# A change to a kernel

A Trainium2 kernel in raw Bass. Each change is traced through the code before it is run; then its result is given, and at the end why.

## The inputs

From the reference program:

~~~python
D_MODEL = 1024
BATCH = 1
SEQ = 1024
DEPTH = 1
D_MIX = D_MODEL
D_SSM = D_MIX // 2
SSM_GROUP = 16
N_SSM_GROUPS = D_SSM // SSM_GROUP
SSM_STATE = 64
N_DIR = 2
DT_MIN = 1e-3
DT_MAX = 1e-1
N_HEADS = 8
QK_NOPE_DIM = 64
QK_ROPE_DIM = 32
V_HEAD_DIM = 64
D_ATTN = N_HEADS * V_HEAD_DIM
Q_LORA_RANK = 256
KV_LORA_RANK = 128
ROPE_THETA = 10000.0
Q_BLOCK = 128
D_IN = D_SSM + Q_LORA_RANK + KV_LORA_RANK + QK_ROPE_DIM
N_EXPERTS = 64
TOP_K = 6
N_EXPERT_GROUPS = 8
TOPK_GROUPS = 4
D_EXPERT = 256
N_SHARED = 1
ROUTED_SCALE = 2.5
EXPERT_BLOCK = 128
DEEPNORM_ALPHA = (2 * DEPTH) ** 0.25
DEEPNORM_BETA = (8 * DEPTH) ** -0.25
LN_EPS = 1e-5
RMS_EPS = 1e-6
kernel_name = "hybrid_s5_mla_moe_deepnorm_encoder"
~~~

The reference program's inputs, by name, type and shape:

~~~text
x: float32 [1, 1024, 1024]
w_in: float32 [1, 1024, 928]
lam_re: float32 [1, 2, 32, 64]
lam_im: float32 [1, 2, 32, 64]
log_dt: float32 [1, 2, 32]
b_re: float32 [1, 2, 32, 64, 16]
b_im: float32 [1, 2, 32, 64, 16]
c_re: float32 [1, 2, 32, 16, 64]
c_im: float32 [1, 2, 32, 16, 64]
d_skip: float32 [1, 512]
w_glu: float32 [1, 512, 512]
b_glu: float32 [1, 512]
q_norm_g: float32 [1, 256]
w_uq: float32 [1, 256, 768]
kv_norm_g: float32 [1, 128]
w_ukv: float32 [1, 128, 1024]
w_o: float32 [1, 1024, 1024]
ln1_g: float32 [1, 1024]
ln1_b: float32 [1, 1024]
w_router: float32 [1, 1024, 64]
router_bias: float32 [1, 64]
we_gate: float32 [1, 64, 1024, 256]
we_up: float32 [1, 64, 1024, 256]
we_down: float32 [1, 64, 256, 1024]
ws_gate: float32 [1, 1024, 256]
ws_up: float32 [1, 1024, 256]
ws_down: float32 [1, 256, 1024]
ln2_g: float32 [1, 1024]
ln2_b: float32 [1, 1024]
~~~

## The kernel

This version passes the check below. Parts that the changes do not touch are left out, as marked.

~~~python
import math
from contextlib import ExitStack
import concourse.bass as bass
from concourse import mybir
f32 = mybir.dt.float32
i32 = mybir.dt.int32
u32 = mybir.dt.uint32
ALU = mybir.AluOpType
ACT = mybir.ActivationFunctionType
AX = mybir.AxisListType
P = 128
D = 1024
SEQ = 1024
T = 8
# ... lines 15 to 19 left out
CH = 16
# ... lines 21 to 23 left out
HEADS = 8
# ... lines 25 to 113 left out
def persistent(nc, ctx, k):
# ... lines 115 to 130 left out
    k.part = const[:, C_PART:C_PART + 1]
# ... lines 132 to 149 left out
def base_phases(nc, dve, k, ch, i, turns):
    sin = base_tables(k)[i][1]
    n = sin.shape[2]
    for d in range(2):
        steps = ((k.chunk[:, 0:FINE], k.chunk[:, ::FINE]), (k.chunkr[:, NC - FINE:], k.chunkr[:, FINE - 1::FINE]))[d][i]
        w = [P, G, n]
        last = nc.vector.tensor_tensor(sin[:, d * G:(d + 1) * G, :], turns[:, d * G:(d + 1) * G].unsqueeze(2).to_broadcast(w),
                                       steps.unsqueeze(1).to_broadcast(w), ALU.mult)
    ch.link(last)
    rounded = k.x[:, 0, 0:2 * G * n].rearrange("p (g n) -> p g n", n=n)
    ch.link(nc.vector.tensor_scalar(rounded, sin, ROUND, -ROUND, ALU.add, ALU.add))
    nc.vector.tensor_tensor(sin, sin, rounded, ALU.subtract).then_inc(k.ph_done, 1)
    dve.wait_ge(k.ph_done, i + 1)
def base_sines(nc, act, k, i):
    cos, sin = base_tables(k)[i]
    act.wait_ge(k.ph_done, i + 1)
    nc.scalar.activation(cos, sin, ACT.Abs).then_inc(k.abs_done, 1)
    act.wait_ge(k.abs_done, i + 1)
    nc.scalar.activation(sin, sin, ACT.Sin, scale=k.sgn2pi)
    nc.scalar.activation(cos, cos, ACT.Sin, scale=-6.2831850, bias=k.half_pi).then_inc(k.base_done, 1)
# ... lines 170 to 192 left out
def project(nc, k, block):
    DG = 2 * G
# ... lines 195 to 197 left out
    with ExitStack() as ctx:
# ... lines 199 to 218 left out
        u_done, u_read, scaled, c_turned, cT_read, own = sem("u_done"), sem("u_read"), sem("scaled"), sem("c_turned"), sem("cT_read"), sem("own")
# ... lines 220 to 229 left out
        prm = sb("prm", [P, 6, DG], f32)
# ... lines 231 to 237 left out
        p_p = p_x[:, 0, 0:4, :].rearrange("p k t -> p (k t)")
# ... lines 239 to 242 left out
        k.u_read, k.c_turned, k.cT_read = u_read, c_turned, cT_read
        @block.sync
        def _(sp):
# ... lines 246 to 272 left out
            for m in range(4):
                sp.wait_ge(u_read, 2 * m + 2)
                sp.dma_start(k.u_d[m * P:(m + 1) * P, :], uT[:, m, :]).then_inc(k.u_out, 16)
        @block.tensor
        def _(pe):
# ... lines 278 to 287 left out
            def turn_c(t):
                pe.wait_ge(scaled, t + 1)
                if t >= 2:
                    pe.wait_ge(cT_read, t - 1)
# ... lines 292 to 311 left out
            for n in range(8):
                m, half = n // 2, n % 2
                if n == 3:
                    pe.wait_ge(par_done, 1)
                    for i in range(6):
                        last = nc.tensor.transpose(p_p[:, i * DG:(i + 1) * DG], par[:, i, :], k.ident[0:DG, 0:DG])
# ... lines 318 to 328 left out
                if n >= 2:
                    pe.wait_ge(u_read, n - 1)
                for kk in range(KD):
                    last = nc.tensor.matmul(p_u[:, n % 2, :], w[:, kk, m * P:(m + 1) * P], xT[:, kk, half * 512:(half + 1) * 512],
                                            start=(kk == 0), stop=(kk == KD - 1))
                last.then_inc(u_done, 1)
            for t in range(T - 2, T):
                turn_c(t)
        @block.scalar
        def _(act):
            for t in range(T):
                act.wait_ge(x_turned, 2 * t + 2)
                nc.scalar.activation(xT[:, 4:8, t * P:(t + 1) * P], p_x[:, t % 2, 4:8, :], ACT.Copy).then_inc(xT_act, 1)
            act.wait_ge(lam_in, 80)
            nc.scalar.activation(dt[:, 1:2], dt[:, 0:1], ACT.Exp).then_inc(dt_done, 1)
            for t in range(T):
                act.wait_ge(c_read, t + 1)
                if t:
                    act.wait_ge(sq_done, 2 * t)
                nc.scalar.activation(sq[:, :], c[:, t, 0:Q_RANK], ACT.Square, accum_out=ssq[:, 0, t:t + 1]).then_inc(sq_done, 1)
                act.wait_ge(sq_done, 2 * t + 1)
                nc.scalar.activation(sq[:, 0:KV_RANK], c[:, t, Q_RANK:Q_RANK + KV_RANK], ACT.Square,
                                     accum_out=ssq[:, 1, t:t + 1]).then_inc(sq_done, 1)
            act.wait_ge(lr_done, 1)
            act.wait_ge(dt_done, 1)
            nc.scalar.activation(mag[:, :], lr[:, :], ACT.Exp, scale=dt[:, 1:2]).then_inc(mag_done, 1)
            act.wait_ge(ang_done, 1)
            nc.scalar.activation(cs[:, :, :], tmp[:, :, :], ACT.Sin).then_inc(cs_done, 1)
            act.wait_ge(ms_done, 1)
            nc.scalar.activation(rms[:, :, :], ms[:, :, :], ACT.Sqrt).then_inc(rms_done, 1)
            for n in range(8):
# ... lines 360 to 367 stand in the diff
            pool.wait_ge(k.base_done, 2)
            tables(nc, Chain(pool, own_t), k, 0)
        @block.vector
        def _(dve):
            ch = Chain(dve, own)
            tt, ts_, stt = nc.vector.tensor_tensor, nc.vector.tensor_scalar, nc.vector.scalar_tensor_tensor
            def keep_c(t):
                dve.wait_ge(c_done, t + 1)
                nc.vector.tensor_copy(c[:, t, 0:NCV], p_c[:, t % 2, 0:NCV]).then_inc(c_read, 1)
            for t in range(T):
                dve.wait_ge(x_turned, 2 * t + 1)
                nc.vector.tensor_copy(xT[:, 0:4, t * P:(t + 1) * P], p_x[:, t % 2, 0:4, :]).then_inc(xT_dve, 1)
                if t:
                    keep_c(t - 1)
            keep_c(T - 1)
            dve.wait_ge(lam_in, 80)
            ts_(lr[:, :], lr[:, :], -1e-4, None, ALU.min).then_inc(lr_done, 1)
            dve.wait_ge(dt_done, 1)
            dve.wait_ge(lr_done, 1)
            ch.link(ts_(th[:, :], li[:, :], dt[:, 1:2], None, ALU.mult))
            ch.link(ts_(turns[:, :], th[:, :], 1.0 / TWO_PI, ROUND, ALU.mult, ALU.add))
            ch.link(ts_(turns[:, :], turns[:, :], -ROUND, None, ALU.add))
            ch.link(stt(th[:, :], turns[:, :], -C1, th[:, :], ALU.mult, ALU.add))
            ch.link(stt(th[:, :], turns[:, :], -C2, th[:, :], ALU.mult, ALU.add))
            ch.link(ts_(th[:, :], th[:, :], PI, -PI, ALU.min, ALU.max))
            nc.vector.tensor_copy(tmp[:, 0, :], th[:, :])
            ch.link(stt(tmp[:, 1, :], th[:, :], -1.0, th[:, :], ALU.mult, ALU.max))
            ts_(tmp[:, 1, :], tmp[:, 1, :], -1.0, math.pi / 2, ALU.mult, ALU.add).then_inc(ang_done, 1)
# ... lines 396 to 436 left out
            dve.wait_ge(par_turned, 1)
            ch.link(nc.vector.tensor_copy(prm[:, :, :], p_p[:, 0:6 * DG].rearrange("p (i g) -> p i g", i=6)))
            dve.sem_inc(prm_kept, 1)
            nc.vector.tensor_copy(k.m8[:, :], prm[:, 5, :])
            dve.wait_ge(b_in, 64)
            wide = [P, DG, CH]
            krb, kib = prm[:, 2, :].unsqueeze(2).to_broadcast(wide), prm[:, 3, :].unsqueeze(2).to_broadcast(wide)
            ch.link(ts_(b2[:, :, :], b2[:, :, :], k.sgn, -1.0, ALU.mult, ALU.mult))
            tt(ba[:, :, :], b1[:, :, :], krb, ALU.mult)
            ch.link(tt(bb[:, :, :], b2[:, :, :], kib, ALU.mult))
            ch.link(tt(k.b1[:, :, :], ba[:, :, :], bb[:, :, :], ALU.add))
            tt(ba[:, :, :], b2[:, :, :], krb, ALU.mult)
            ch.link(tt(bb[:, :, :], b1[:, :, :], kib, ALU.mult))
            ch.link(tt(k.b2[:, :, :], ba[:, :, :], bb[:, :, :], ALU.subtract))
            nc.vector.memset(k.pw[:, 0, :, 0:1], 1.0)
            nc.vector.memset(k.pw[:, 1, :, 0:1], 0.0)
            nc.vector.tensor_copy(k.pw[:, 0, :, 1], prm[:, 0, :])
            ch.link(nc.vector.tensor_copy(k.pw[:, 1, :, 1], prm[:, 1, :]))
            for m in (1, 2, 4):
                w = [P, DG, m]
                re, im = k.pw[:, 0, :, 1:1 + m], k.pw[:, 1, :, 1:1 + m]
                sr, si = k.pw[:, 0, :, m:m + 1].to_broadcast(w), k.pw[:, 1, :, m:m + 1].to_broadcast(w)
                tt(pt[:, 0, :, 0:m], re, sr, ALU.mult)
                tt(pt[:, 1, :, 0:m], im, si, ALU.mult)
                tt(pt[:, 2, :, 0:m], re, si, ALU.mult)
                ch.link(tt(pt[:, 3, :, 0:m], im, sr, ALU.mult))
                tt(k.pw[:, 0, :, 1 + m:1 + 2 * m], pt[:, 0, :, 0:m], pt[:, 1, :, 0:m], ALU.subtract)
# ... lines 464 to 469 stand in the diff
            nc.vector.tensor_copy(k.c2[:, :, :], ci)
            ts_(k.e1[:, :, :], cr, k.sgn, None, ALU.mult)
            dve.wait_ge(g_in, 48)
            for t in range(T):
                cols = slice(t * P, (t + 1) * P)
                dve.wait_ge(c_turned, t + 1)
                nc.vector.tensor_scalar(k.cqT[:, 0, cols], p_c[:, t % 2, 0:P], gq[:, 0:1], None, ALU.mult)
                nc.vector.tensor_scalar(k.cqT[:, 1, cols], p_c[:, t % 2, P:2 * P], gq[:, 1:2], None, ALU.mult)
                nc.vector.tensor_scalar(k.ckvT[:, cols], p_c[:, t % 2, 2 * P:3 * P], gkv[:, 0:1], None, ALU.mult)
# ... lines 479 to 486 stand in the diff
    return nc.scalar.activation(k.glu_a[m], k.glu_a[m], ACT.Sigmoid, scale=GELU * CUBE)
def gelu_product(nc, k, m):
    return nc.vector.tensor_tensor(k.glu_s[m], k.glu_s[m], k.glu_a[m], ALU.mult)
def attend_and_scan(nc, k, block):
    SCALE = DQ ** -0.5
    GB = 4
    NG = 2 * GB
    S = T + 1
    NPAIR = T // 2
    with ExitStack() as ctx:
        sb, ps, sem = makers(nc, ctx, "att", k.held)
        wq, wkv, w_in = k.wq, k.wkv, k.head_in
        qT = sb("qT", [P, 2, SEQ], f32)
        v = sb("v", [P, 2, T, DV], f32)
        nmax = sb("nmax", [P, 2], f32)
        total = sb("total", [P, T], f32)
        rtotal = sb("rtotal", [P, 2, 2], f32)
        pr = sb("pr", [P, 2, SEQ], f32)
        prT = sb("prT", [P, 2, T, P], f32)
        oh = sb("oh", [P, P], f32)
        U = k.ring_a[:, :].rearrange("p (g n) -> p g n", g=G)
        vs = sb("vs", [P, NG, T, CH], f32)
        bs = sb("bs", [P, 2, NG, CH], f32)
        ed = sb("ed", [P, 2, NG, S, CH], f32)
        vsT = sb("vsT", [P, NG, P], f32)
        ysb = sb("ysb", [P, GB, NC], f32)
        ka = sb("ka", [CH, GB, 2 * T - 1, CH], f32)
        kd = sb("kd", [CH, GB, CH], f32)
        kt = sb("kt", [P, GB, T * CH], f32)
        ra = sb("ra", [P, 2, GB, NC], f32)
        cross = sb("cross", [P, GB, S, CH], f32)
        gr = sb("gr", [P, GB, NC], f32)
        gc = sb("gc", [P, NG, NC + 1], f32)
        skip = sb("skip", [P, 4], f32)
        rb = cross[:, :, :, :].rearrange("p g s c -> p (g s c)")[:, 0:GB * NC].rearrange("p (g n) -> p g n", g=GB)
        pool_cross = k.x[:, 0, 0:GB * S * CH].rearrange("p (g s c) -> p g s c", g=GB, s=S)
        p_s = ps("p_s", [P, 2, SEQ])
        p_t = ps("p_t", [P, T, P])
        p_o = ps("p_o", [P, 512])
        p_p = ps("p_p", [P, 512])
        banks = [p_s[:, 0, half * 512:(half + 1) * 512] for half in range(2)]
        quarters = p_p[:, :].rearrange("p (r n) -> p r n", r=GB)
        kT = k.kT
        part_done, part_kept, q_nope = sem("part_done"), sem("part_kept"), sem("q_nope")
        scored, topped, probs, p_turned, pT_kept = sem("scored"), sem("topped"), sem("probs"), sem("p_turned"), sem("pT_kept")
        o_done, oh_kept, o_turned, o_read, own = sem("o_done"), sem("oh_kept"), sem("o_turned"), sem("o_read"), sem("own")
        u_in, y_out, kt_in = [sem(f"u_in{i}") for i in range(2)], sem("y_out"), sem("kt_in")
        vs_done, vs_turned, vsT_kept, ed_done = sem("vs_done"), sem("vs_turned"), sem("vsT_kept"), sem("ed_done")
        k_done, k_kept, ka_done = sem("k_done"), sem("k_kept"), sem("ka_done")
        v_done, v_read, g_done, y_done, y_kept, own_s = sem("v_done"), sem("v_read"), sem("g_done"), sem("y_done"), sem("y_kept"), sem("own_s")
        skip_done, cubed, squared, own_p, yu_in = sem("skip_done"), sem("cubed"), sem("squared"), sem("own_p"), [sem(f"yu_in{m}") for m in range(4)]
        w_glu_in, skip_in = sem("w_glu_in"), sem("skip_in")
# ... lines 539 to 545 stand in the diff
            ch.link(eng.tensor_tensor(other[:, :, 0:n, :], pi.unsqueeze(3).to_broadcast(w), y.unsqueeze(2).to_broadcast(w), ALU.mult))
            return eng.tensor_tensor(out, out, other[:, :, 0:n, :], op)
        def inputs(eng, ch, other, b, d):
            dg = slice(b * GB + d * G, (b + 1) * GB + d * G)
            pw = k.pb[:, :, dg, 1:S] if d == 0 else k.pw[:, :, dg, 0:T]
            combine(eng, ch, vs[:, d * GB:(d + 1) * GB], other, pw[:, 0], pw[:, 1], k.b1[:, dg, :], k.b2[:, dg, :], ALU.add, T).then_inc(vs_done, 1)
            ch.eng.wait_ge(vs_done, b * 2 + d + 1)
        def edge(eng, ch, other, b, d):
            dg, own_rows = slice(b * GB + d * G, (b + 1) * GB + d * G), slice(d * GB, (d + 1) * GB)
            pw = (k.pw, k.pb)[d][:, :, dg, :]
            eng.tensor_copy(bs[:, b % 2, own_rows, :], k.b1[:, dg, :])
            combine(eng, ch, ed[:, b % 2, own_rows], other, pw[:, 0], pw[:, 1], k.e1[:, dg, :], k.c2[:, dg, :], ALU.subtract, S).then_inc(ed_done, 1)
# ... lines 558 to 568 stand in the diff
            sp.sem_inc(y_out, 1)
            uv = k.u_d.rearrange("(g c) (j n) -> j c g n", c=CH, j=T)
            yv = k.ys_d.rearrange("(g c) (j n) -> j c g n", c=CH, j=T)
            sp.wait_ge(k.u_out, 16 * 4)
            sp.wait_ge(k.u_read, 8)
            sp.wait_ge(k.c_turned, T)
            sp.wait_ge(k.cT_read, T)
            for i, (first, end) in enumerate(((0, 2 * GB), (2 * GB, G))):
                for j in range(T):
                    sp.dma_start(U[j * CH:(j + 1) * CH, first:end, :], uv[j][:, first:end, :]).then_inc(u_in[i], 16)
            with sp.Fori(0, HEADS // 2 - 1) as hh:
                for u in range(2):
# ... lines 581 to 593 stand in the diff
            sp.wait_ge(y_out, 16 * T * (HEADS - 2) + 1)
# ... lines 595 to 603 stand in the diff
            sp.wait_ge(skip_in, 16 * 8)
# ... lines 605 to 617 stand in the diff
                if b >= 2:
                    pool.wait_ge(g_done, 2 * (b - 1))
                tables(nc, ch, k, b)
        @block.tensor
        def _(pe):
            def scores(h, u, t):
                for half in range(2):
                    last = nc.tensor.matmul(p_s[:, t % 2, half * 512:(half + 1) * 512], qT[:, u, t * P:(t + 1) * P],
                                            kT[:, u, half * 512:(half + 1) * 512], start=True, stop=True)
                last.then_inc(scored, 1)
            def part(h, u, i, p_p=p_p):
                what = PARTS[i]
                if what == "q":
                    for kk in range(2):
                        last = nc.tensor.matmul(p_p[:, :], wq[:, u, kk, :], k.cqT[:, kk, i * 512:(i + 1) * 512],
                                                start=(kk == 0), stop=(kk == 1))
                elif what == "k":
                    for half in range(2):
                        last = nc.tensor.matmul(p_p[half * NOPE:(half + 1) * NOPE, :], wkv[:, u, 0:NOPE],
                                                k.ckvT[:, half * 512:(half + 1) * 512], start=True, stop=True)
                else:
                    for t in range(T):
                        last = nc.tensor.matmul(p_p[:, t * DV:(t + 1) * DV], k.ckvT[:, t * P:(t + 1) * P], wkv[:, u, NOPE:],
                                                start=True, stop=True)
                last.then_inc(part_done, 1)
            def turn_vs(b, d):
                pe.wait_ge(vs_done, b * 2 + d + 1)
                for r in range(GB):
                    last = nc.tensor.transpose(quarters[:, r, :], vs[:, d * GB + r].rearrange("p j c -> p (j c)"), k.ident)
                last.then_inc(vs_turned, 1)
            def kernels(b, u, d):
                pe.wait_ge(ed_done, b * 2 + 2 - d)
                for r in range(GB):
                    last = nc.tensor.matmul(p_p[QD * r:QD * r + CH, 0:P], bs[:, u, d * GB + r, :],
                                            ed[:, u, d * GB + r, d:d + T, :].rearrange("p j c -> p (j c)"), start=True, stop=True)
                last.then_inc(k_done, 1)
            def effects(b, d):
                pe.wait_ge(u_in[d], 16 * T)
                for r in range(GB):
                    last = nc.tensor.matmul(quarters[:, r, :], vsT[:, d * GB + r, :],
                                            U[:, bass.ds(b * GB + r, 1), :].rearrange("p a n -> p (a n)"), start=True, stop=True)
                last.then_inc(v_done, 1)
            def outputs(b, u):
                pe.wait_ge(kt_in, b * 16 * T + 16 * T)
                pe.wait_ge(g_done, b * 2 + 2)
                for r in range(GB):
                    out = quarters[:, r, :]
                    nc.tensor.matmul(out, kt[:, r, :], U[:, bass.ds(b * GB + r, 1), :].rearrange("p a n -> p (a n)"), start=True, stop=False)
                    for d in range(2):
                        gd = d * GB + r
                        last = nc.tensor.matmul(out, ed[:, u, gd, 1 - d:1 - d + T, :].rearrange("p j c -> p (j c)"), gc[:, gd, d:d + NC],
                                                start=False, stop=(d == 1))
                last.then_inc(y_done, 1)
            def turn_pair(pair):
                pe.wait_ge(oh_kept, pair + 1)
                nc.tensor.transpose(p_o[:, 256:256 + P], oh[:, :], k.ident).then_inc(o_turned, 1)
            def between(hh, u, t, following):
                h = hh * 2 + u
                kept = h * NP + NP
                if t == 0:
                    pe.wait_ge(vsT_kept, h * 2 + 2)
                    effects(h, 0)
                if t == 1:
# ... lines 681 to 718 stand in the diff
                    n, pair = h * T + t, h * NPAIR + t // 2
                    pe.wait_ge(probs, n + 1)
                    if t + 2 < T:
                        scores(h, u, t + 2)
                    elif following:
                        if t + 2 == T:
                            pe.wait_ge(part_kept, h * NP + 2 * NP - 1)
                        scores(h + 1, 1 - u, t + 2 - T)
                    if t and t % 2 == 0:
                        turn_pair(pair - 1)
                    if t % 2:
                        pe.wait_ge(pT_kept, n * 2)
                    for half in range(2):
                        for r in range(4):
                            j = half * 4 + r
                            last = nc.tensor.transpose(p_t[:, j, :], pr[:, t % 2, j * P:(j + 1) * P], k.ident)
                        last.then_inc(p_turned, 1)
                    between(hh, u, t, following)
                    if t % 2:
                        pe.wait_ge(pT_kept, n * 2 + 2)
                        if t == 1:
                            pe.wait_ge(part_kept, h * NP + NP)
                        pe.wait_ge(o_read, pair + 1)
                        for j in range(T):
                            for s in range(2):
# ... lines 744 to 750 stand in the diff
            pe.wait_ge(k.cT_read, 4)
            part(0, 0, 0, banks[0])
            pe.wait_ge(k.cT_read, T)
            part(0, 0, 1, p_p)
            part(0, 0, 2, banks[1])
            part(0, 0, 3, p_o)
            pe.wait_ge(part_kept, NP)
            for t in range(2):
                scores(0, 0, t)
            for d in range(2):
                if d:
                    pe.wait_ge(vsT_kept, d)
                turn_vs(0, d)
            with pe.Fori(0, HEADS // 2 - 1) as hh:
                for u in range(2):
                    head(hh, u, True)
            head(HEADS // 2 - 1, 0, True)
            head(HEADS // 2 - 1, 1, False)
        @block.scalar
        def _(act):
            def keep_part(h, u, i, p_p=p_p):
                what = PARTS[i]
                act.wait_ge(part_done, h * NP + (i + 1))
                if what == "q":
                    nc.scalar.activation(qT[0:NOPE, u, i * 512:(i + 1) * 512], p_p[0:NOPE, :], ACT.Copy, scale=SCALE).then_inc(q_nope, 1)
                elif what == "k":
                    nc.scalar.activation(kT[0:NOPE, u, 0:512], p_p[0:NOPE, :], ACT.Copy)
                    nc.scalar.activation(kT[0:NOPE, u, 512:SEQ], p_p[NOPE:2 * NOPE, :], ACT.Copy).then_inc(part_kept, 1)
                else:
                    nc.scalar.activation(v[:, u].rearrange("p t n -> p (t n)"), p_p[:, :], ACT.Copy).then_inc(part_kept, 1)
# ... lines 781 to 784 left out
            def keep_vsT(b, d):
                act.wait_ge(vs_turned, b * 2 + d + 1)
                nc.scalar.activation(vsT[:, d * GB:(d + 1) * GB, :], quarters, ACT.Copy).then_inc(vsT_kept, 1)
            def keep_kernels(b, d):
                act.wait_ge(k_done, b * 2 + 2 - d)
                for r in range(GB):
                    got = p_p[QD * r:QD * r + CH, 0:P].rearrange("c (l d) -> c l d", d=CH)
                    if d:
                        last = nc.scalar.activation(ka[:, r, 0:T, :], got, ACT.Copy)
                    else:
                        nc.scalar.activation(kd[:, r, :], got[:, 0, :], ACT.Copy)
                        last = nc.scalar.activation(ka[:, r, T:, :], got[:, 1:, :], ACT.Copy)
                last.then_inc(k_kept, 1)
            def keep_outputs(b):
                act.wait_ge(y_out, b * 16 * T + 1)
                act.wait_ge(y_done, b + 1)
                nc.scalar.activation(ysb[:, :, :], quarters, ACT.Copy).then_inc(y_kept, 1)
            def keep_pair(pair):
                act.wait_ge(o_done, pair + 1)
                nc.scalar.activation(oh[:, :], p_o[:, 0:P], ACT.Copy).then_inc(oh_kept, 1)
            def square(m):
                act.wait_ge(skip_done, m + 1)
                nc.scalar.activation(k.glu_a[m], k.glu_s[m], ACT.Square).then_inc(squared, 1)
            def head(hh, u, following):
                h = hh * 2 + u
                for t in range(T):
                    n, pair = h * T + t, h * NPAIR + t // 2
                    if following or t + 1 < T:
                        exponent(n + 1, (t + 1) % T)
# ... lines 814 to 835 stand in the diff
            act.wait_ge(k.cT_read, T)
            for i, bank in enumerate((banks[0], p_p, banks[1], p_o)):
                keep_part(0, 0, i, bank)
            exponent(0, 0)
            for d in range(2):
                keep_vsT(0, d)
            with act.Fori(0, HEADS // 2 - 1) as hh:
                for u in range(2):
                    head(hh, u, True)
            head(HEADS // 2 - 1, 0, True)
            head(HEADS // 2 - 1, 1, False)
            act.wait_ge(cubed, 1)
            gelu_sigmoid(nc, k, 0)
        @block.vector
        def _(dve):
            tt = nc.vector.tensor_tensor
            def keep_rope(h, u, i, p_p=p_p):
                cols = slice(i * 512, (i + 1) * 512)
                dve.wait_ge(q_nope, h * 2 + i + 1)
                nc.vector.scalar_tensor_tensor(qT[NOPE:P, u, cols], p_p[NOPE:P, :], SCALE, k.rope[NOPE:P, cols],
                                               ALU.mult, ALU.mult).then_inc(part_kept, 1)
            def top(n, t):
                dve.wait_ge(scored, n + 1)
                nc.vector.tensor_reduce(nmax[:, t % 2:t % 2 + 1], p_s[:, t % 2, :], AX.X, ALU.max, negate=True).then_inc(topped, 1)
            def finish(ch, h, i):
                dve.wait_ge(o_turned, h * NPAIR + i + 1)
                ch.link(nc.vector.reciprocal(rtotal[:, i % 2, :], total[:, 2 * i:2 * i + 2]))
                for s in range(2):
# ... lines 864 to 869 left out
            def unturn(ch, b, u, d):
# ... lines 871 to 876 left out
                dve.sem_inc(v_read, 1)
                ch.link(tt(ra[:, d], ra[:, d], rb, ALU.subtract))
            def scan(ch, b, d):
                for r in range(GB):
                    decay = k.m8[:, bass.ds(b * GB + d * G + r, 1)].to_broadcast([P, NC])
                    src, out = ra[:, d, r, :], gr[:, r, :]
                    if d:
                        src, out = src[:, ::-1], out[:, ::-1]
                    last = nc.vector.tensor_tensor_scan(out, decay, src, 0.0, ALU.mult, ALU.add)
                ch.link(last)
            def turn(ch, b, u, d):
                own_rows, off = slice(d * GB, (d + 1) * GB), 1 - d
                out = gc[:, own_rows, off:off + NC]
                tt(out, gr[:, :, :], k.cos_t[u][:, own_rows, :], ALU.mult)
                crossed(ch, gr, k.sin_t[u][:, own_rows, :])
                tt(out, out, rb, ALU.add).then_inc(g_done, 1)
                dve.wait_ge(g_done, b * 2 + d + 1)
            def add_kernels(b):
                dve.wait_ge(k_kept, b * 2 + 2)
                tt(ka[:, :, T - 1, :], ka[:, :, T - 1, :], kd[:, :, :], ALU.add).then_inc(ka_done, 1)
            def skipped(m):
                y = k.glu_s[m]
                dve.wait_ge(yu_in[m], 32)
                if m == 0:
                    dve.wait_ge(skip_in, 16 * 8)
                nc.vector.scalar_tensor_tensor(y, k.glu_a[m], skip[:, m:m + 1], y, ALU.mult, ALU.add).then_inc(skip_done, 1)
            def cube(m):
                dve.wait_ge(squared, m + 1)
                gelu_cube(nc, k, m).then_inc(cubed, 1)
            def head(hh, u, following):
                h = hh * 2 + u
# ... lines 908 to 915 stand in the diff
                        unturn(chs, h, u, t)
                    if t and t % 2 == 0:
                        finish(ch, h, t // 2 - 1)
# ... lines 919 to 929 stand in the diff
                    if following and t == 5:
                        turn(chs, h, u, 1)
                    if not following:
                        if t in (4, 5, 6):
                            skipped(t - 4)
                        if t in (6, 7):
                            cube(t - 6)
                finish(ch, h, NPAIR - 1)
                assert ch.n == NPAIR, ch.n
                assert chs.n == STATE_LINKS, chs.n
                if not following:
                    cube(2)
                    skipped(3)
            dve.wait_ge(k.c_turned, T)
            dve.wait_ge(k.u_read, 8)
            dve.wait_ge(k.cT_read, T)
            nc.vector.memset(gc[:, 0:GB, 0:1], 0.0)
            nc.vector.memset(gc[:, GB:NG, NC:NC + 1], 0.0)
# ... lines 948 to 962 stand in the diff
                    head(hh, u, True)
            head(HEADS // 2 - 1, 0, True)
            head(HEADS // 2 - 1, 1, False)
def shared_gate_up(nc, k, n, part, sums):
    half, f = n // KF, n % KF
    for kk in range(KD):
        last = nc.tensor.matmul(sums[:, part * 512:(part + 1) * 512], k.ws_gu[:, kk, part * F + f * P:part * F + (f + 1) * P],
                                k.x1T[:, kk, half * 512:(half + 1) * 512], start=(kk == 0), stop=(kk == KD - 1))
    return last
def load_gate_up(eng, k, slot, expert):
    one = bass.ds(expert, 1)
    for part, w in enumerate((k.we_gate, k.we_up)):
        eng.dma_start(k.moe_gu[slot][:, part, :], w[0].rearrange("e (p k) f -> e p (k f)", k=KD)[one].rearrange("e p w -> (e p) w")).then_inc(k.gu_in[slot], 16)
def load_down(eng, k, slot, expert):
    eng.dma_start(k.moe_dn[slot][:, :], k.we_down[0].rearrange("e (p k) n -> e p (k n)", k=KF)[bass.ds(expert, 1)].rearrange("e p w -> (e p) w")).then_inc(k.dn_in[slot], 16)
def load_expert(eng, k, slot, expert):
    load_gate_up(eng, k, slot, expert)
    load_down(eng, k, slot, expert)
def mix_norm_route(nc, k):
    with ExitStack() as ctx:
        sb, ps, sem = makers(nc, ctx, "mix", k.held)
        w_o = k.mix_w
        w_r = sb("w_r", [P, KD, N_EXPERTS], f32)
        r_bias = sb("r_bias", [P, N_EXPERTS], f32)
        g1 = sb("g1", [P, D], f32)
        b1 = sb("b1", [P, D], f32)
        oT = sb("oT", [P, 2, 4, P], f32)
# ... lines 990 to 1045 left out
        def _(sp):
# ... lines 1047 to 1055 left out
            for part in range(BLOCKS // P):
                sp.dma_start(k.slot_d[part * P * P:(part + 1) * P * P, :].rearrange("(b s) o -> b (s o)", s=P),
# ... lines 1058 to 1096 left out
        def _(pe):
# ... lines 1098 to 1167 left out
            def shared(n, part):
# ... lines 1169 to 1172 left out
                last = shared_gate_up(nc, k, n, part, p_m[:, n % 2, :])
                if part:
# ... lines 1175 to 1193 left out
            for n in range(2, 4):
                for part in range(2):
                    shared(n, part)
# ... lines 1197 to 1248 left out
        def _(dve):
# ... lines 1250 to 1357 left out
            ch.link(nc.vector.tensor_scalar(le[:, :], over_end[:, :], k.part, None, ALU.is_le))
# ... lines 1359 to 1362 left out
            ch.link(nc.vector.scalar_tensor_tensor(where[:, 2:3], where[:, 2:3], -1.0, k.part, ALU.mult, ALU.add))
# ... lines 1364 to 1780 left out
def kernel(**inputs):
# ... lines 1782 to 1786 left out
    for name in _INS:
        a = _np.ascontiguousarray(inputs[name])
# ... lines 1789 to 1797 left out
~~~

## The check

Each version is built for the chip and then run in the instruction-level simulator with its race detector on. The run must end, and the outputs must be finite and agree with the reference within bounds. A version can fail by a data race, a semaphore race, a deadlock, NaN or inf, wrong values, a read of memory that it has not written, or a refusal by the build. The simulator fills memory that was never written with NaN and refuses most reads of bytes that still belong to an earlier tile.

## Change 1, to the kernel above

~~~diff
--- before.py
+++ after.py
@@ -360,8 +360,8 @@
                 m, half = n // 2, n % 2
                 act.wait_ge(u_done, n + 1)
                 nc.scalar.activation(uT[:, m, half * 512:(half + 1) * 512], p_u[:, n % 2, :], ACT.Copy).then_inc(u_read, 1)
-                if n >= 6:
-                    base_sines(nc, act, k, n - 6)
+                if n in (5, 6):
+                    base_sines(nc, act, k, n - 5)
         @block.gpsimd
         def _(pool):
             pool.wait_ge(x_turned, 2 * T)
@@ -464,6 +464,8 @@
                 ch.link(tt(k.pw[:, 1, :, 1 + m:1 + 2 * m], pt[:, 2, :, 0:m], pt[:, 3, :, 0:m], ALU.add))
             for i in range(2):
                 ch.link(nc.vector.tensor_copy(k.pb[:, i, :, :], k.pw[:, i, :, ::-1]))
+            for i in range(2):
+                base_phases(nc, dve, k, ch, i, prm[:, 4, :])
             dve.wait_ge(cm_turned, 1)
             cr = p_x[:, 0].rearrange("p a (g c) -> p (a g) c", c=CH)
             ci = p_x[:, 1].rearrange("p a (g c) -> p (a g) c", c=CH)
@@ -479,8 +481,6 @@
                 for u in range(2):
                     last = nc.vector.tensor_copy(k.kT[NOPE:P, u, cols], p_c[NOPE:P, t % 2, 3 * P:4 * P])
                 last.then_inc(cT_read, 1)
-                if t in (1, 3):
-                    base_phases(nc, dve, k, ch, t // 2, prm[:, 4, :])
 def gelu_cube(nc, k, m):
     return nc.vector.scalar_tensor_tensor(k.glu_a[m], k.glu_a[m], 1.0 / CUBE, k.glu_s[m], ALU.add, ALU.mult)
 def gelu_sigmoid(nc, k, m):
@@ -539,7 +539,7 @@
         PARTS = ("q", "q", "k", "v")
         NP = len(PARTS)
         STATE_LINKS = 2 * 4
-        FIRST = 4
+        FIRST = 2
         def combine(eng, ch, out, other, pr, pi, x, y, op, n):
             w = [P, GB, n, CH]
             eng.tensor_tensor(out, pr.unsqueeze(3).to_broadcast(w), x.unsqueeze(2).to_broadcast(w), ALU.mult)
@@ -558,11 +558,12 @@
             ch.eng.wait_ge(ed_done, b * 2 + 2 - d)
         @block.sync
         def _(sp):
-            def batch(b):
+            def send_kernels(b):
                 sp.wait_ge(ka_done, b + 1)
                 for j in range(T):
                     sp.dma_start(kt[j * CH:(j + 1) * CH, :, :],
                                  ka[:, :, T - 1 - j:2 * T - 1 - j, :].rearrange("c g l d -> c g (l d)")).then_inc(kt_in, 16)
+            def send_outputs(b):
                 sp.wait_ge(y_kept, b + 1)
                 for j in range(T):
                     sp.dma_start(yv[j][:, bass.ds(b * GB, GB), :], ysb[j * CH:(j + 1) * CH, :, :]).then_inc(y_out, 16)
@@ -581,13 +582,15 @@
                     h = hh * 2 + u
                     sp.wait_ge(part_done, h * NP + NP)
                     load_heads(sp, k, h + 2, u)
-                    batch(h)
+                    send_kernels(h)
+                    send_outputs(h)
             sp.dma_start(k.glu_w[:, :, :], k.w_glu[0].rearrange("(k p) n -> p k n", p=P)).then_inc(w_glu_in, 16)
             for m in range(4):
                 rows = slice(m * P, (m + 1) * P)
                 sp.dma_start(skip[:, m:m + 1], k.d_skip[0, rows].rearrange("(p o) -> p o", o=1)).then_inc(skip_in, 16)
                 sp.dma_start(k.glu_b[:, m:m + 1], k.b_glu[0, rows].rearrange("(p o) -> p o", o=1)).then_inc(skip_in, 16)
-            batch(HEADS - 2)
+            send_kernels(HEADS - 2)
+            send_outputs(HEADS - 2)
             sp.wait_ge(k.tab_made, HEADS)
             for m in range(4):
                 sp.dma_start(k.glu_a[m], k.u_d[m * P:(m + 1) * P, :]).then_inc(yu_in[m], 16)
@@ -595,9 +598,10 @@
             sp.wait_ge(g_done, 2 * (HEADS - 1))
             for m in range(2):
                 sp.dma_start(k.glu_s[m], k.ys_d[m * P:(m + 1) * P, :]).then_inc(yu_in[m], 16)
+            send_kernels(HEADS - 1)
             sp.wait_ge(g_done, 2 * HEADS)
             sp.dma_start(k.glu_s[2], k.ys_d[2 * P:3 * P, :]).then_inc(yu_in[2], 16)
-            batch(HEADS - 1)
+            send_outputs(HEADS - 1)
             sp.wait_ge(y_out, 16 * T * HEADS + 1)
             sp.dma_start(k.glu_s[3], k.ys_d[3 * P:4 * P, :]).then_inc(yu_in[3], 16)
             sp.wait_ge(w_glu_in, 16)
@@ -605,13 +609,14 @@
         @block.gpsimd
         def _(pool):
             ch = Chain(pool, own_p)
+            pool.wait_ge(vs_done, 1)
+            for d in (1, 0):
+                edge(nc.gpsimd, ch, pool_cross, 0, d)
             for b in range(1, HEADS):
                 for d in range(2):
                     pool.wait_ge(vs_turned, 2 * (b - 1) + d + 1)
                     inputs(nc.gpsimd, ch, pool_cross, b, d)
-                if b == 1:
-                    pool.wait_ge(ed_done, 2)
-                else:
+                if b >= 2:
                     pool.wait_ge(y_done, b - 1)
                 for d in (1, 0):
                     edge(nc.gpsimd, ch, pool_cross, b, d)
@@ -681,38 +686,39 @@
                     pe.wait_ge(v_read, h * 2 + 1)
                     effects(h, 1)
                 if t == 2:
+                    pe.wait_ge(v_read, h * 2 + 2)
+                    kernels(h, u, 1)
+                if t == 3:
                     pe.wait_ge(k_kept, h * 2 + 1)
                     kernels(h, u, 0)
+                if t == 4 and following:
+                    pe.wait_ge(part_kept, kept + 1)
+                    part(h + 1, 1 - u, 1)
+                if t == 5 and following:
+                    pe.wait_ge(part_kept, kept + 2)
+                    part(h + 1, 1 - u, 2)
+                if t == 5 and not following:
+                    pe.wait_ge(k_kept, h * 2 + 2)
+                    outputs(h, u)
+                if t == 6 and following:
+                    pe.wait_ge(part_kept, kept + NP)
+                    outputs(h, u)
+                if t == 7 and following:
+                    pe.wait_ge(y_kept, h + 1)
+                    turn_vs(h + 1, 0)
+            def behind(hh, u, t, following):
+                h = hh * 2 + u
+                kept = h * NP + NP
                 if t == 3 and following:
                     pe.wait_ge(w_in[1 - u], (hh + u) * 64 + 64)
                     pe.wait_ge(k_kept, h * 2 + 2)
                     part(h + 1, 1 - u, 0)
-                if t == 4 and following:
-                    pe.wait_ge(part_kept, kept + 2)
-                    part(h + 1, 1 - u, 2)
                 if t == 5 and following:
                     pe.wait_ge(part_kept, kept + 3)
                     part(h + 1, 1 - u, 3)
-                if t == 5 and not following:
-                    pe.wait_ge(k_kept, h * 2 + 2)
-                    outputs(h, u)
-                if t == 6 and following:
+                if t == 7 and following:
                     pe.wait_ge(vsT_kept, h * 2 + 3)
-                    outputs(h, u)
-                if t == 7 and following:
-                    pe.wait_ge(y_kept, h + 1)
                     turn_vs(h + 1, 1)
-            def behind(h, u, t, following):
-                kept = h * NP + NP
-                if t == 1:
-                    pe.wait_ge(v_read, h * 2 + 2)
-                    kernels(h, u, 1)
-                if t == 3 and following:
-                    pe.wait_ge(part_kept, kept + 1)
-                    part(h + 1, 1 - u, 1)
-                if t == 5 and following:
-                    pe.wait_ge(part_kept, kept + NP)
-                    turn_vs(h + 1, 0)
             def head(hh, u, following):
                 h = hh * 2 + u
                 for t in range(T):
@@ -744,7 +750,7 @@
                                 last = nc.tensor.matmul(p_o[s * DV:(s + 1) * DV, 0:P], v[:, u, j, :], prT[:, s, j, :],
                                                         start=(j == 0), stop=(j == T - 1))
                         last.then_inc(o_done, 1)
-                        behind(h, u, t, following)
+                        behind(hh, u, t, following)
                 turn_pair(pair)
             pe.wait_ge(w_in[0], 64)
             pe.wait_ge(k.u_read, 8)
@@ -814,22 +820,20 @@
                     for half in range(2):
                         act.wait_ge(p_turned, 2 * n + half + 1)
                         nc.scalar.activation(prT[:, t % 2, 4 * half:4 * half + 4, :], p_t[:, 4 * half:4 * half + 4, :], ACT.Copy).then_inc(pT_kept, 1)
-                    if t == 2:
-                        keep_kernels(h, 0)
-                    if following and t in (3, 4, 5):
-                        keep_part(h + 1, 1 - u, (0, 2, 3)[t - 3])
+                    if t in (2, 3):
+                        keep_kernels(h, 3 - t)
+                    if following and t in (4, 5):
+                        keep_part(h + 1, 1 - u, t - 3)
                     if t == (6 if following else 5):
                         keep_outputs(h)
                     if following and t == 7:
-                        keep_vsT(h + 1, 1)
+                        keep_vsT(h + 1, 0)
                     if t % 2:
                         keep_pair(pair)
-                    if t == 1:
-                        keep_kernels(h, 1)
-                    if following and t == 3:
-                        keep_part(h + 1, 1 - u, 1)
-                    if following and t == 5:
-                        keep_vsT(h + 1, 0)
+                    if following and t in (3, 5):
+                        keep_part(h + 1, 1 - u, 0 if t == 3 else 3)
+                    if following and t == 7:
+                        keep_vsT(h + 1, 1)
                     if not following and t in (5, 6, 7):
                         square(t - 5)
             act.wait_ge(k.c_turned, T)
@@ -908,8 +912,10 @@
                 ch = Chain(dve, own, h * NPAIR)
                 chs = Chain(dve, own_s, h * STATE_LINKS + FIRST)
                 for t in range(T):
-                    if following and t == 4:
-                        keep_rope(h + 1, 1 - u, 1)
+                    if t == 4:
+                        add_kernels(h)
+                        if following:
+                            keep_rope(h + 1, 1 - u, 0)
                     if following or t + 2 < T:
                         top(h * T + (t + 2), (t + 2) % T)
                     if t < 2:
@@ -919,11 +925,10 @@
                     if t == 2:
                         scan(chs, h, 0)
                     if t == 3:
-                        add_kernels(h)
                         turn(chs, h, u, 0)
+                    if t == 4:
                         if following:
-                            keep_rope(h + 1, 1 - u, 0)
-                    if t == 4:
+                            keep_rope(h + 1, 1 - u, 1)
                         scan(chs, h, 1)
                         if not following:
                             turn(chs, h, u, 1)
@@ -948,15 +953,13 @@
             dve.sem_inc(o_read, 1)
             dve.wait_ge(k.u_out, 16 * 4)
             chs = Chain(dve, own_s)
-            inputs(nc.vector, chs, cross, 0, 0)
             dve.wait_ge(k.rope_in, 16)
             keep_rope(0, 0, 0, banks[0])
+            keep_rope(0, 0, 1, p_p)
+            inputs(nc.vector, chs, cross, 0, 0)
+            top(0, 0)
             inputs(nc.vector, chs, cross, 0, 1)
-            keep_rope(0, 0, 1, p_p)
-            for t in range(2):
-                top(t, t)
-            for d in (1, 0):
-                edge(nc.vector, chs, cross, 0, d)
+            top(1, 1)
             assert chs.n == FIRST
             with dve.Fori(0, HEADS // 2 - 1) as hh:
                 for u in range(2):
~~~

### Trace

1. Hunks, in order.
   - `base_sines` on ScalarE moves from n=6,7 to n=5,6 (k.ph_done, k.abs_done, k.base_done).
   - `base_phases` on VectorE moves ahead of `cm_turned` (base tables, k.x[:,0], own, ph_done). The calls at t=1,3 go.
   - `FIRST` goes from 4 to 2.
   - SP `batch` splits into `send_kernels` (ka_done, kt, kt_in) and `send_outputs` (y_kept, y_out). For the last head, the first part moves before `g_done 2*HEADS`.
   - GpSimd takes over `edge(0, d)` behind `vs_done >= 1`, and loses the wait `ed_done >= 2` at b=1.
   - PE `between`/`behind` reorder kernels, part and turn_vs on p_p.
   - ScalarE `head` and VectorE `head` follow that order.
   - VectorE prologue: both `keep_rope` calls come before both `inputs`, `top` is interleaved, and the edges go.

2. `base_phases`/`base_sines`. Could ScalarE at n=5 wait for ever? `act.wait_ge(k.ph_done, 1)` comes after u_read has reached 6. PE at n=7 needs `u_read >= 6`, so it runs. VectorE reaches `base_phases` after `par_turned`, which PE raises around n=3, and `b_in`. Its earlier ScalarE needs (dt, mag, cs, rms) precede the n loop. No cycle shows. At i=1, n=6 needs ph_done 2, which VectorE supplies without ScalarE. The scratch k.x[:,0] was read by PE's first turn, and VectorE has already waited on `x_turned` up to 15. `prm[:, 4, :]` is written by the prm copy, followed by `ch.link`. Where the base tables and cos_t lie is left out, so no finding rests on that.

3. `FIRST`. Each `combine` has one `ch.link`. Two `inputs` give chs.n = 2, which equals FIRST. The head's STATE_LINKS stay 8, because `add_kernels`, `top` and `keep_rope` do not link through chs. The assertion closes.

4. SP. kt is overwritten by `send_kernels(7)` after `send_outputs(6)` waited on y_kept 7, which follows PE's outputs(6). So no outstanding reader of kt remains. PE's outputs(7) needs kt_in 128*8 and g_done 16. SP sends kernels before waiting on g_done 16, and VectorE's turn does not need SP, so no cycle.

5. Steady state on p_p, for head h with `following`.
   - t=2: PE waits v_read 2h+2, then kernels d=1. ScalarE keeps them at t=2, k_kept 2h+1.
   - t=3: kernels d=0, kept at t=3, k_kept 2h+2. `behind` then issues part 0.
   - t=4: VectorE runs `add_kernels`, `keep_rope(..,0)`, so part_kept = kept+1. PE issues part 1; ScalarE keeps it at t=4 and VectorE's second keep_rope gives kept+2.
   - t=5: part 2 gives kept+3, and `behind` issues part 3, which gives kept+4.
   - t=6: outputs wait for kept+4, kt_in and g_done 2h+2 (turn at t=5). The score wait kept+3 is met.
   - t=7: turn_vs d=0 after y_kept, and d=1 after vsT_kept 2h+3.
   
   Each PE wait is fed by a step that does not need a later PE step. part_kept has two incrementing engines, but each intermediate count is reached serially. The prologue waits only for the whole NP. This closes.

6. GpSimd `edge(0, d)`. Who wrote k.e1, k.c2, k.b1, k.pw? VectorE did, in project, before its kT copies raised cT_read. VectorE waits `k.cT_read >= T` before issuing `inputs(0,0)`, whose end raises vs_done to 1, and GpSimd waits for that 1. The reads are ordered. ed_done goes 1, 2 by GpSimd alone, each waited with `ed_done, b * 2 + 2 - d`, so the b=1 wait that went is met anyway. ed and bs slot 1 have no earlier reader.

7. vs_done has two producers: VectorE for counts 1 and 2, GpSimd from 3 up. Is GpSimd's first increment still ordered behind VectorE's second? GpSimd at b=1, d=0 does `pool.wait_ge(vs_turned, 1)`, then `inputs(..., 1, 0)`, which ends in `.then_inc(vs_done, 1)`. vs_turned reaches 1 from `turn_vs(0, 0)`, which waits only `vs_done >= 1`, after `pe.wait_ge(part_kept, NP)` and the two scores.

8. Before the change, VectorE ran inputs(0,0), rope 0, inputs(0,1), rope 1. part_kept = 4 needs both ropes plus k and v, and rope 1 came after inputs(0,1) and its own wait on vs_done 2. So PE could not pass `part_kept >= NP`, nor raise vs_turned, before vs_done was 2. GpSimd's increment was always the third.

9. After the change VectorE runs rope 0, rope 1, inputs(0,0), top(0,0), inputs(0,1), top(1,1). part_kept reaches 4 before any vs_done increment. PE scores, sees vs_done 1, turns vs rows 0 to 3 and raises vs_turned to 1. GpSimd, after its two edges, may run inputs(1,0) and raise vs_done while VectorE's inputs(0,1) is unfinished.
   
   Does another wait order the two? GpSimd's printed waits in `attend_and_scan` up to there are vs_done 1, its own ed_done and own_p, and vs_turned 1. The second edge adds only own_p 2 and ed_done 2, which GpSimd itself raises. top(0,0) waits for scored, which orders VectorE after PE, the wrong direction. None closes it.

10. Consequence: `turn_vs(0, 1)` waits `vs_done >= 2`, and VectorE itself waits `vs_done >= 2` after inputs(0,1). Either can be met by VectorE's second increment or by GpSimd's first. If GpSimd's arrives first, PE transposes vs[GB:NG] before VectorE has finished them. In actual timing GpSimd has two edges to do first (the Trainium skill's GPSIMD page puts two-input work at about half VectorE's rate), so values would likely be right, but timing is no ordering. The wait that different increments can meet remains.

11. Other prologue places. GpSimd's inputs(1,0) writes vs[0:GB], already turned, and VectorE writes the other half with scratch `cross`, while GpSimd uses k.x, so those two do not collide. `rb` also lies in `cross`, but is used by VectorE only. `top(0, 0)` waits on scored 1, which needs part_kept 4, and both ropes are ahead on VectorE. No deadlock.

12. Weighing: the pipeline reorder, the chain counts and the SP split close. The one open fault is the lost ordering on vs_done between VectorE's second increment and GpSimd's first, with PE's `vs_done >= 2` the ambiguous wait. A data race on vs[GB:NG] would follow from the same hole, but the semaphore is where it is met first. The forecast is a semaphore race.

Verdict before the run: it fails with a semaphore race (chance of passing: 10 in 100).

### Result

The version failed with a semaphore race.

~~~text
SemaphoreRace: Pool (I-1033) increments semaphore 164:att_vs_done from 2 to 3 and is not ordered after DVE (I-3125)'s wait for it >= 2, which can be met by DVE (I-3123) (incremented it to 2) and also by this update: on hardware the wait may pass after either.
~~~

## Trying a fix

Step 9 found it: semaphore 164, `att_vs_done`, goes from 2 to 3 by GpSimd's `inputs(..., 1, 0)` (I-1033), unordered against VectorE's wait for 2 (I-3125) and VectorE's own increment to 2 (I-3123). GpSimd must wait for that increment; after its edges it delays neither of them.

~~~diff
--- before.py
+++ after.py
@@ -613,4 +613,5 @@
             for d in (1, 0):
                 edge(nc.gpsimd, ch, pool_cross, 0, d)
+            pool.wait_ge(vs_done, 2)
             for b in range(1, HEADS):
                 for d in range(2):
~~~

Before GpSimd increments `vs_done`, only VectorE's two increments exist, so the new wait orders count 3 after both. The waits for 2 on VectorE and PE are then unambiguous. VectorE's `inputs(0, 1)` needs `scored` from PE and nothing from GpSimd after its edges, so no deadlock follows. No count or space changes. The remaining risk is a second fault in the reordered head or in the left-out base tables, hidden by this early failure. Chance of passing: 82 in 100.

The patched version passed the check.

The passing run confirms that the added wait removes the race and brings no deadlock in the simulator; the patched version was not run on a chip. The patch cures the fault: GpSimd's first increment now follows both of VectorE's. It gives up only the overlap of GpSimd's first `inputs` with VectorE's unfinished `inputs(nc.vector, chs, cross, 0, 1)`, and leaves the edges early. No second place needed mending.

## Why change 1 failed

An increment that could also meet another engine's wait must be ordered after that wait, or after the increments that the wait counts. The message names the missing order after the wait; the patched version supplies the other order, after the counted increments.

Before the change, `keep_rope(0, 0, 1, p_p)` behind VectorE's second `inputs` held back PE's `part_kept, NP`, and so GpSimd.

On a chip, `turn_vs(0, 1)` could transpose unfinished `vs[GB:NG]`; whether real timing reaches that is not run.

The trace in hindsight. The forecast was right, by the true cause. Step 9 decided it, with step 8 naming the lost protection. Step 9's "part_kept reaches 4 before any vs_done increment" is too strong: ScalarE supplies two of the four counts, for k and v, and no printed wait orders them before VectorE's `inputs(0, 0)`; part_kept merely no longer depends on vs_done, which is enough for the fault.

Step 12 gives only one of two such waits in "PE's `vs_done >= 2` the ambiguous wait": PE's wait is ambiguous too, but the message names VectorE's own wait, which step 10 had listed beside PE's. The possible race on `vs[GB:NG]` is the same hole, and the patched version closes it as well.

Step 10's "values would likely be right" is a timing guess: the edges may already be done while VectorE waits in `top(0, 0)`. Step 2 rested partly on left-out lines for where par_turned rises and for the k.x layout. The patched version's pass settles, for the checker, the doubts on deadlock, chain counts and the SP split.

To carry over. When a change reorders work around a counting semaphore that several engines increment, check for each wait that every increment it does not count is still ordered after that wait or after the increments it counts. The old order may have come through waits on unrelated semaphores.
